# A change to a kernel

A Trainium2 kernel in raw Bass. Each change is traced through the code before it is run; then its result is given, and at the end why.

## The inputs

From the reference program:

~~~python
D_MODEL = 1024
BATCH = 1
SEQ = 256
DEPTH = 2
DEC_BATCH = 8
DEC_SEQ = 8
PAST_LEN = 2048
PAGE_SIZE = 128
D_RNN = D_MODEL
N_RNN_HEADS = 16
RNN_BLOCK = D_RNN // N_RNN_HEADS
RG_CONV_W = 4
RG_C = 8.0
D_CONV = D_MODEL
CC_CONV_W = 31
D_FF = 2816
N_EXPERTS = 8
TOP_K = 2
D_FF_EXPERT = 1408
N_DENSE = (DEPTH + 1) // 2
N_MOE = DEPTH // 2
D_IN = 2 * D_RNN + 2 * D_CONV + 2 * D_MODEL
EPS = 1e-6
kernel_name = "hybrid_rglru_conformer_adaln_moe_step"
_drawn_inputs = setup_inputs
def setup_inputs(seed: int = 0) -> dict:
    key = jax.random.key(seed)
    ks = iter(jax.random.split(key, 48))
    nrm = lambda shape, s: jax.random.normal(next(ks), shape, jnp.float32) * s
    D = D_MODEL
    u = jax.random.uniform(next(ks), (DEPTH, D_RNN), jnp.float32, 0.9, 0.999)
    a0 = u ** (1.0 / RG_C)
    rg_lambda = jnp.log(a0) - jnp.log1p(-a0)
    return {
        "x_prompt": nrm((BATCH, SEQ, D), 1.0),
        "x_sample": nrm((DEC_BATCH, DEC_SEQ, D), 1.0),
        "c_prompt": nrm((BATCH, D), 1.0),
        "c_sample": nrm((DEC_BATCH, D), 1.0),
        "state_rglru_h": nrm((DEPTH, DEC_BATCH, D_RNN), 0.5),
        "state_rglru_conv": nrm((DEPTH, DEC_BATCH, RG_CONV_W - 1, D_RNN), 1.0),
        "state_cconv": nrm((DEPTH, DEC_BATCH, CC_CONV_W - 1, D_CONV), 0.5),
        "ada_w": nrm((DEPTH, D, 6 * D), 0.5 * D ** -0.5),
        "ada_b": nrm((DEPTH, 6 * D), 0.02),
        "norm1_g": 1.0 + nrm((DEPTH, D), 0.02),
        "norm2_g": 1.0 + nrm((DEPTH, D), 0.02),
        "w_in": nrm((DEPTH, D, D_IN), D ** -0.5),
        "rg_conv_w": nrm((DEPTH, RG_CONV_W, D_RNN), RG_CONV_W ** -0.5),
        "rg_conv_b": nrm((DEPTH, D_RNN), 0.02),
        "rg_wa": nrm((DEPTH, N_RNN_HEADS, RNN_BLOCK, RNN_BLOCK), RNN_BLOCK ** -0.5),
        "rg_ba": nrm((DEPTH, D_RNN), 0.02),
        "rg_wx": nrm((DEPTH, N_RNN_HEADS, RNN_BLOCK, RNN_BLOCK), RNN_BLOCK ** -0.5),
        "rg_bx": nrm((DEPTH, D_RNN), 0.02),
        "rg_lambda": rg_lambda,
        "w_branch_a": nrm((DEPTH, D_RNN, D), D_RNN ** -0.5),
        "cc_dw_w": nrm((DEPTH, CC_CONV_W, D_CONV), CC_CONV_W ** -0.5),
        "cc_dw_b": nrm((DEPTH, D_CONV), 0.02),
        "cc_ln_g": 1.0 + nrm((DEPTH, D_CONV), 0.02),
        "cc_ln_b": nrm((DEPTH, D_CONV), 0.02),
        "w_branch_b": nrm((DEPTH, D_CONV, D), D_CONV ** -0.5),
        "b_branch_b": nrm((DEPTH, D), 0.02),
        "w_out": nrm((DEPTH, D, D), D ** -0.5),
        "ffn_w_gate": nrm((N_DENSE, D, D_FF), D ** -0.5),
        "ffn_w_up": nrm((N_DENSE, D, D_FF), D ** -0.5),
        "ffn_w_down": nrm((N_DENSE, D_FF, D), D_FF ** -0.5),
        "moe_router_w": nrm((N_MOE, D, N_EXPERTS), D ** -0.5),
        "moe_router_b": nrm((N_MOE, N_EXPERTS), 0.01),
        "moe_w_gate": nrm((N_MOE, N_EXPERTS, D, D_FF_EXPERT), D ** -0.5),
        "moe_w_up": nrm((N_MOE, N_EXPERTS, D, D_FF_EXPERT), D ** -0.5),
        "moe_w_down": nrm((N_MOE, N_EXPERTS, D_FF_EXPERT, D), D_FF_EXPERT ** -0.5),
        "final_norm_g": 1.0 + nrm((D,), 0.02),
    }
def setup_inputs(seed=0):
    import zlib
    import numpy as np
    out = dict(_drawn_inputs(seed))
    spreads = {}
    factors = {'rg_ba': 8.0, 'rg_bx': 3.862, 'final_norm_g': 2.953}
    for name, (base, spread) in spreads.items():
        noise = np.random.default_rng([zlib.crc32(name.encode()), seed]).standard_normal(out[name].shape)
        drawn = base * np.exp(spread * noise) if base else spread * noise
        out[name] = __import__('jax').numpy.asarray(drawn.astype(out[name].dtype))
    for name, factor in factors.items():
        out[name] = (out[name] * factor).astype(out[name].dtype)
    return out
~~~

## The kernel

This version passes the check below. Parts that the changes do not touch are left out, as marked.

~~~python
from contextlib import ExitStack
import concourse.bass as bass
from concourse import mybir
F32 = mybir.dt.float32
F32R = mybir.dt.float32r
I32 = mybir.dt.int32
ALU = mybir.AluOpType
ACT = mybir.ActivationFunctionType
AX = mybir.AxisListType
P = 128
DEPTH = 2
D = 1024
NT = D // P
TP = 256
NB, TS = 8, 8
T = TP + NB * TS
NSEQ = 1 + NB
KR, KC = 4, 31
PR, PC = KR - 1, KC - 1
XR_W = PR + TP + NB * (PR + TS)
U_W = PC + TP + NB * (PC + TS)
NF = 2816 // P
# ... lines 23 to 41 left out
for _l in range(DEPTH):
    for _name, _w in (("n1g", NT), ("n2g", NT), ("rgw", KR * NT), ("rgb", NT), ("ba", NT), ("bx", NT),
                      ("lam", NT), ("ccw", KC * NT), ("ccb", NT), ("lng", NT), ("lnb", NT), ("bbb", NT),
# ... lines 45 to 58 left out
def build(nc, stream, ada, moe, cols_d, cst_d, wrg_d, x_d, rc_d, cc_d, y_o, h_o, rc_o, cc_o):
    with ExitStack() as ctx:
# ... lines 61 to 63 left out
        def place(name, shape, dt, offset=None):
# ... lines 65 to 67 left out
            if offset is None:
# ... lines 69 to 82 left out
        rstd = place("rstd", [P, T], F32)
# ... lines 84 to 99 left out
        gy = place("gy", [P, NT, T], F32)
        sga = place("sga", [P, NT, T], F32)
        upad = place("upad", [P, NT, U_W], F32)
# ... lines 103 to 106 left out
        xc = place("xc", [P, NT, T], F32)
        sgb = place("sgb", [P, NT, T], F32, o_xc)
        o_a = at[0]
        ab = place("ab", [P, NT, T], F32)
        q_hi = place("q_hi", [P, NT, T], F32R, o_a)
        o_b = at[0]
        bb = place("bb", [P, NT, T], F32)
        q_lo = place("q_lo", [P, NT, T], F32R, o_b)
# ... lines 115 to 145 left out
        def col(name, l, i):
            n = _COL[name, l] if l is not None else _COL[name]
            return cols[:, bass.ds(n + i, 1)]
        def cv(name, l, w):
            n = _COL[name, l] if l is not None else _COL[name]
# ... lines 151 to 162 left out
        tmp_used = sem("tmp_used")
# ... lines 164 to 172 left out
        sq_ready = sem("sq_ready")
        stat_done = sem("stat_done")
        std_ready = sem("std_ready")
        xs_ready = sem("xs_ready")
        hn_ready = sem("hn_ready")
        norm_ready = sem("norm_ready")
# ... lines 179 to 183 left out
        q_ready = sem("q_ready")
        conv_step = sem("conv_step")
        ln_cent = sem("ln_cent")
        ln_act = sem("ln_act")
        v_ready = sem("v_ready")
        m_ready = sem("m_ready")
        dve_c = sem("dve_c")
# ... lines 191 to 216 left out
        x_final = sem("x_final")
        y_out = sem("y_out")
        r_act = sem("r_act")
        def seg(buf, i, hist, off):
            w = hist + TS
            p0 = hist + TP
            prompt = buf[:, i, off:off + TP]
            s = buf[:, i, p0:p0 + NB * w].rearrange("p (b t) -> p b t", b=NB)[:, :, off:off + TS]
            return prompt, s
        def samples(ap):
            return ap[:, TP:T].rearrange("p (b t) -> p b t", b=NB)
        def samples8(buf):
            return buf[:, :, TP:T].rearrange("p i (b t) -> p i b t", b=NB)
        def bc_t(ap):
            return ap.unsqueeze(2).broadcast_to([P, NB, TS])
        def stages(l):
            c = C_LAYER[l]
            return dict(gg=c, xr=c + 16, yr=c + 24, ga=c + 32, ba=c + 40, gb=c + 48, bb=c + 56, wo=c + 64,
                        gu=c + 72, dn=c + 72 + 2 * NF)
        E_OFF = (0, NF - NT)
        T_BASE = (0, 16 + 8 + 8 + 2 * NF + NT)
        T_GU = 32
        CONVS = 2 * NT * (KR + KC)
# ... lines 240 to 245 left out
        def _(e):
# ... lines 247 to 251 left out
            with e.Fori(0, NSLICE // 4 - 1) as g:
# ... lines 253 to 255 left out
            def chunk(c_static, c):
                s = c_static % RING
# ... lines 258 to 261 left out
            def run(c0, n):
                k, r = n // 4, n % 4
                if k:
                    with e.Fori(0, k) as g:
                        for j in range(4):
                            e.wait_ge(lo_ready, g * 4 + (c0 + j - RING + 1))
                            chunk(c0 + j, g * 4 + (c0 + j))
                for j in range(4 * k, n):
                    e.wait_ge(lo_ready, c0 + j - RING + 1)
                    chunk(c0 + j, c0 + j)
            def states(l):
                for i in range(NT):
                    for buf, h, src in ((xrp, PR, rc_d), (upad, PC, cc_d)):
                        e.dma_start(buf[:, i, h + TP:].rearrange("p (b t) -> p b t", b=NB)[:, :, 0:h],
# ... lines 276 to 279 left out
            run(RING, st0["bb"] - RING)
            def store_states(l):
# ... lines 282 to 285 left out
                e.wait_ge(tmp_used, T_BASE[l] + 16)
                e.dma_start(cc_o[l, :, :, 0, :], upad[:, :, TP:TP + PC]).then_inc(out_done, 16)
                for i in range(NT):
                    e.dma_start(cc_o[l, :, i, 1:NSEQ, :], upad[:, i, PC + TP:].rearrange(
                        "p (b t) -> p b t", b=NB)[:, :, TS:TS + PC]).then_inc(out_done, 16)
            store_states(0)
            run(st0["bb"], 8 + 4)
            e.wait_ge(out_done, STORES)
            e.wait_ge(m_ready, NT)
# ... lines 295 to 297 left out
            run(st0["wo"] + 4, 4 + 4)
            e.wait_ge(norm_ready, 2 * NT)
            e.dma_start(adas[1][1][:], ada[NSLICE + 1]).then_inc(ada_landed[1], 16)
            with e.Fori(0, 5) as g:
# ... lines 302 to 309 left out
            run(st1["gg"], 4)
            e.wait_ge(chunk_done, st1["gg"])
            states(1)
            run(st1["gg"] + 4, 72 - 4 - 16)
            store_states(1)
            run(st1["bb"], 16)
# ... lines 316 to 331 left out
            with e.Fori(1, nblk) as b:
# ... lines 333 to 338 left out
            for i in range(NT):
                e.wait_ge(y_out, i + 1)
                e.dma_start(y_o[:, i, :], bb[:, i, :]).then_inc(out_done, 16)
            e.wait_ge(out_done, DEPTH * STORES + 16 * NT)
        @block.gpsimd
        def _(e):
# ... lines 345 to 347 left out
            def low(c_static, c):
                s = c_static % RING
                e.wait_ge(hi_ready, c + 1)
                e.tensor_tensor(wlo[:, s, :], raw[:, s, :], whi[:, s, :].bitcast(F32), ALU.subtract
                                ).then_inc(lo_ready, 1)
            def run(c0, n):
                k = n // 4
                with e.Fori(0, k) as g:
                    for j in range(4):
                        low(c0 + j, g * 4 + (c0 + j))
                for c in range(c0 + 4 * k, c0 + n):
                    low(c, c)
            def pads():
                e.memset(upad[:, :, 0:PC], 0.0).then_inc(pad_ready, 1)
                e.memset(xrp[:, :, 0:PR], 0.0).then_inc(pad_ready, 1)
            for c in range(4):
                low(c, c)
            e.wait_ge(ada_rows, NSLICE)
            pads()
            g1 = stages(1)["gg"]
# ... lines 368 to 370 left out
            run(g1 + 4, NCHUNK - g1 - 4)
            e.wait_ge(routed, 1)
            nblk = e.value_load(nbi[0:1, 0:1], min_val=NE, max_val=NBLK - 1)
            with e.Fori(0, nblk) as b:
                for q in range(2, MPER, 3):
                    e.wait_ge(m_hi, b * MPER + (q + 1))
                    e.tensor_tensor(mlo[:, q % MSPL, :], mraw[:, q % MRAW, :], mhi[:, q % MSPL, :].bitcast(F32),
                                    ALU.subtract).then_inc(m_lo_pool, 1)
        @block.tensor
        def _(e):
            def split_mm(out, w, x2, start, stop):
                e.matmul(out, w[0], x2[0], start=start, stop=False)
                e.matmul(out, w[0], x2[1], start=False, stop=False)
# ... lines 384 to 406 stand in the diff
                for k in range(NT):
                    q = 32 * (k % 4)
                    mm = e.matmul(ps[5][q:q + 32, :], csil[:, k, :], mk[:, k, :], start=k < 4, stop=k >= 4)
                mm.then_inc(ada_rows, 1)
            def turn(s):
                e.wait_ge(row_copied, s + 2)
                e.wait_ge(mod_copied, s + 1)
                for j in range(4):
                    mm = e.matmul(ps[6][:, NSEQ * j:NSEQ * (j + 1)], modrow[:, j * P:(j + 1) * P],
                                  ct("sel", NSEQ), start=True, stop=True)
                mm.then_inc(ada_turned, 1)
            def stat(buf, waits):
                for i in range(NT):
                    if i in waits:
                        e.wait_ge(*waits[i])
# ... lines 422 to 428 stand in the diff
            e.wait_ge(csil_ready, 1)
            with e.Fori(0, NSLICE // 4) as g:
                for slot in range(4):
                    rows(slot, g * 4 + slot, g * 16 + 16, adas[0][slot])
                    turn(g * 4 + slot)
# ... lines 434 to 469 stand in the diff
                            s = cs % RING
# ... lines 471 to 481 stand in the diff
                    with e.Fori(0, 5) as g:
                        for h in range(2):
                            four(g * 8 + 4, h, False)
                            rows(h, g * 2 + (NSLICE + 2 + h), g * 16 + 16 * 5, adas[1][h])
                            turn(g * 2 + (NSLICE + 2 + h))
                    e.wait_ge(evac_done, st["dn"])
                    e.wait_ge(mod_copied, 2 * NSLICE + 1)
                    def down(cs, k, start, stop):
                        s = cs % RING
                        e.wait_ge(lo_ready, k + (st["dn"] + 1))
                        e.wait_ge(tmp_used, k * 2 + (T_GU + 2))
                        for m in range(NT):
                            mm = split_mm(ps[m][:, 0:T], wtile(s, m),
                                          (h_hi[:, bass.ds(k, 1), :].rearrange("p a t -> p (a t)"),
                                           h_lo[:, bass.ds(k, 1), :].rearrange("p a t -> p (a t)")), start, stop)
                        mm.then_inc(chunk_done, 1)
                    for k in range(4):
                        down(st["dn"] + k, k, k == 0, False)
                    with e.Fori(0, 4) as g:
                        for j in range(4):
                            down(st["dn"] + 4 + j, g * 4 + (4 + j), False, False)
# ... lines 503 to 508 stand in the diff
                    mm = e.matmul(ps[0][0:m, t * NE:(t + 1) * NE], bb[:, k, t * P:t * P + m],
                                  cols[:, n:n + NE], start=k == 0, stop=k == NT - 1)
            mm.then_inc(r_pe, 1)
            for t, m in enumerate(TT):
                for i in range(NT):
                    mm = e.transpose(ps[2 + 2 * t + i // 4][0:m, (i % 4) * P:(i % 4 + 1) * P],
                                     bb[:, i, t * P:t * P + m], ident)
            mm.then_inc(r_pe, 1)
            e.wait_ge(r_dve, 2)
            sel = route[:, R_SEL:R_SEL + 24]
            for t in range(4):
                for u in range(3 if t == 0 else t):
                    w = ones[:] if t == 0 or u < t - 1 else ct("tri", P)
# ... lines 522 to 535 left out
            with e.Fori(0, nblk) as b:
# ... lines 537 to 585 left out
            norm(4)
        @block.scalar
        def _(e):
            links = [0]
            def link(ins):
                links[0] += 1
                ins.then_inc(act_c, 1)
                e.wait_ge(act_c, links[0])
            def high(c_static, c):
                s = c_static % RING
                e.wait_ge(raw_landed[s], (c - c_static) * 4 + 16 * (c_static // RING + 1))
                if c_static >= RING:
                    e.wait_ge(chunk_done, c - (RING - 1))
                e.activation(whi[:, s, :], raw[:, s, :], ACT.Copy).then_inc(hi_ready, 1)
            def stage(l, c0, n, evac, t0=None, splits=True):
                def one(c_static, c):
                    e.wait_ge(chunk_done, c + 1)
                    if t0 is not None and c_static - c0_first + t0 >= RING:
                        e.wait_ge(tmp_used, c - c0_first + (t0 - RING + 1))
                    evac(c_static - c0_first, c - c0_first, ps[c_static % RING][:, 0:T]).then_inc(evac_done, 1)
# ... lines 606 to 616 stand in the diff
            def tile(buf, i):
                return buf[:, bass.ds(i, 1), :].rearrange("p a t -> p (a t)")
            def ada_copy(s):
                e.wait_ge(ada_rows, s + 1)
                e.wait_ge(ada_turned, s + 1)
                e.activation(modrow[:], ps[5][:], ACT.Copy).then_inc(row_copied, 1)
            def mod_copy(l, s):
# ... lines 624 to 638 stand in the diff
                    for i in range(NT):
                        e.wait_ge(xs_ready, NT * n + i + 1)
                        e.activation(bb[:, i, :], bb[:, i, :], ACT.Copy, scale=col("fg", None, i)
                                     ).then_inc(y_out, 1)
                    return
                for i in range(NT):
                    e.wait_ge(xs_ready, NT * n + i + 1)
                    e.activation(bb[:, i, 0:TP], bb[:, i, 0:TP], ACT.Identity,
                                 scale=mod[l][:, 24 * k + 8 + i, 0:1], bias=mod[l][:, 24 * k + i, 0:1]
                                 ).then_inc(hn_ready, 1)
            e.sem_inc(row_copied, 1)
            e.sem_inc(mod_copied, 1)
            e.wait_ge(x_in, 48)
            e.wait_ge(const_ready, 3)
            e.activation(csil[:, :, 0:NSEQ], cv("c", None, NT * NSEQ).rearrange("p (k b) -> p k b", b=NSEQ),
                         ACT.Silu).then_inc(csil_ready, 1)
            for l in range(DEPTH):
                link(e.activation(small[:, 0, l, :], cv("lam", l, NT), ACT.Abs))
            for l in range(DEPTH):
                e.activation(small[:, 1, l, :], small[:, 0, l, :], ACT.Exp, scale=-1.0).then_inc(csil_ready, 1)
            with e.Fori(0, NSLICE) as s:
                ada_copy(s)
                mod_copy(0, s)
            for c in range(RING):
                high(c, c)
# ... lines 664 to 670 stand in the diff
                def evac_xr(j, i, p):
                    e.activation(xrp[:, bass.ds(i, 1), PR:PR + TP].rearrange("p a t -> p (a t)"), p[:, 0:TP],
                                 ACT.Copy)
                    return e.activation(sa_of(xrp, i, PR), samples(p), ACT.Copy)
                def sa_of(buf, i, hist):
                    w = hist + TS
# ... lines 677 to 720 stand in the diff
                    gu = lambda j, i, p: e.activation(tmp[:, j % RING, :], p, ACT.Silu if j % 2 == 0 else ACT.Copy)
                    def four(g8, c0):
                        for j in range(4):
                            c = g8 + (c0 + j)
                            e.wait_ge(chunk_done, c + 1)
                            e.wait_ge(tmp_used, c + (T_GU - st["gu"] - RING + 1))
                            gu(j, None, ps[(c0 + j) % RING][:, 0:T]).then_inc(evac_done, 1)
                            high(c0 + j + RING, c + RING)
                    four(0, st["gu"])
                    ada_copy(NSLICE + 1)
                    mod_copy(1, NSLICE + 1)
                    with e.Fori(0, 5) as g:
                        for h in range(2):
                            four(g * 8, st["gu"] + 4 + 4 * h)
                            ada_copy(g * 2 + (NSLICE + 2 + h))
                            mod_copy(1, g * 2 + (NSLICE + 2 + h))
                    with e.Fori(0, NF // 4) as g:
                        for j in range(4):
                            high(st["dn"] + 4 + j, g * 4 + (st["dn"] + 4 + j))
                    for c in range(st["dn"] + 20 + 4, st["dn"] + NF + 4):
                        high(c, c)
                    e.wait_ge(chunk_done, st["dn"] + NF)
                    for m in range(NT):
                        e.wait_ge(tmp_used, T_GU + 2 * NF + m - 3)
# ... lines 745 to 762 left out
            with e.Fori(0, nblk) as b:
# ... lines 764 to 770 left out
                for q in range(MPER):
# ... lines 772 to 777 left out
                    if q == 8:
                        e.wait_ge(wt_done, b + 1)
                        e.wait_ge(sc_done, b * NT + 1)
                        e.activation(wct[:], ps[5][:, 0:T], ACT.Copy).then_inc(wct_ready, 1)
                        e.wait_ge(ht_done, b + 1)
                        for n, (bank, w) in enumerate(((4, 512), (0, 512), (1, 384))):
                            ins = e.activation(hT_hi[:, 4 * n:4 * n + w // P, :].rearrange("p a s -> p (a s)"),
                                               ps[bank][:, 0:w], ACT.Copy)
                        ins.then_inc(hT_hi_ready, 1)
                        gathered(b + 1)
                    if q >= 8:
                        j = q - 8
                        e.wait_ge(m_done, b * MPER + (q + 1))
                        e.activation(yblk[:, j * DW:(j + 1) * DW], ps[(2 + j) % 4][:, 0:DW],
# ... lines 792 to 798 stand in the diff
            def link(ins):
                links[0] += 1
                ins.then_inc(dve_c, 1)
                e.wait_ge(dve_c, links[0])
            def low(n, out, hi, src):
                return e.tensor_tensor(out, src, hi.bitcast(F32), ALU.subtract)
            def bc_tiles(ap, w):
                return ap.unsqueeze(1).broadcast_to([P, NT, w])
            def bc_seq(ap):
                return ap.unsqueeze(3).broadcast_to([P, NT, NB, TS])
            def norm(n, split):
                l, k = n // 2, n % 2
                e.wait_ge(std_ready, (1, 3, 4, 6, 7)[n])
                link(e.reciprocal(rstd[:], std[:]))
                if n == 4:
# ... lines 814 to 834 stand in the diff
                        for src, out in ((pr, dst[:, i, 0:TP]), (sa, samples(dst[:, i, :]))):
                            if k == 0:
                                ins = e.tensor_scalar(out, src, col(w, l, i), col(b, l, i), ALU.mult, ALU.add)
                            else:
                                e.wait_ge(conv_step, conv_n[0] - 3)
                                ins = e.scalar_tensor_tensor(out=out, in0=src, scalar=col(w, l, k * NT + i),
                                                             in1=out, op0=ALU.mult, op1=ALU.add)
                            ins.then_inc(conv_step, 1)
                            conv_n[0] += 1
            def finish_mod(l):
                e.wait_ge(mod_copied, NSLICE * (l + 1) + 1)
                m = mod[l]
                link(e.tensor_tensor(m[:], m[:], cv("adab", l, 48).unsqueeze(2).broadcast_to([P, 48, NSEQ]), ALU.add))
                for k, g in ((8, "n1g"), (32, "n2g")):
# ... lines 849 to 854 left out
            def residual(l, k, i, src, last):
                e.scalar_tensor_tensor(out=x[:, i, 0:TP], in0=src[:, 0:TP], scalar=mod[l][:, k + i, 0:1],
                                       in1=x[:, i, 0:TP], op0=ALU.mult, op1=ALU.add)
                link(e.tensor_tensor(samples(src), samples(src), bc_t(mod[l][:, k + i, 1:]), ALU.mult))
                e.tensor_tensor(samples(x[:, i, :]), samples(x[:, i, :]), samples(src), ALU.add
                                ).then_inc(last, 1)
            e.sem_inc(acc_done, 1)
# ... lines 862 to 870 left out
                link(e.scalar_tensor_tensor(out=lam2[6], in0=lam2[6], scalar=1.0 / (2 * k + 1), in1=lam2[5],
                                            op0=ALU.add, op1=ALU.mult))
            link(e.scalar_tensor_tensor(out=lam2[6], in0=lam2[6], scalar=1.0, in1=lam2[4], op0=ALU.add,
                                        op1=ALU.mult))
            for l in range(DEPTH):
                link(e.tensor_scalar(small[:, 7, l, :], cv("lam", l, NT), -1.0, 0.0, ALU.mult, ALU.max))
            link(e.scalar_tensor_tensor(out=lam2[6], in0=lam2[6], scalar=2.0, in1=lam2[7], op0=ALU.mult,
                                        op1=ALU.add))
            link(e.tensor_scalar(sp8[:].rearrange("p l i -> p (l i)"), lam2[6], -8.0, None, ALU.mult))
            flat = lambda buf: buf[:].rearrange("p i t -> p (i t)")
            for l in range(DEPTH):
                st = stages(l)
                tb, eo = T_BASE[l], E_OFF[l]
                finish_mod(l)
# ... lines 885 to 901 stand in the diff
                if l:
                    e.wait_ge(out_done, STORES * l)
# ... lines 904 to 910 stand in the diff
                e.scalar_tensor_tensor(out=flat(th), in0=flat(xc), scalar=1.0, in1=flat(th), op0=ALU.add,
                                       op1=ALU.mult).then_inc(rg_sq, 1)
                e.wait_ge(rg_root, l + 1)
                link(e.tensor_tensor(flat(bb), flat(bb), flat(th), ALU.mult))
                first = lambda buf: samples8(buf)[:, :, :, 0]
                h9 = hlast[:, :, 1:]
                link(e.tensor_tensor(h9, first(ab), cv("h0", l, NT * NB).rearrange("p (i b) -> p i b", b=NB),
                                     ALU.mult))
                link(e.tensor_tensor(first(bb), first(bb), h9, ALU.add))
                e.memset(first(ab), 0.0).then_inc(dve_c, 1)
                e.memset(ab[:, :, 0], 0.0).then_inc(dve_c, 1)
                links[0] += 2
                e.wait_ge(dve_c, links[0])
                link(e.tensor_tensor_scan(flat(xc), flat(ab), flat(bb), 0.0, ALU.mult, ALU.add))
# ... lines 925 to 945 stand in the diff
                    tm = tmp[:, i % RING, :]
                    link(e.tensor_tensor(tm, tm, sgb[:, i, :], ALU.mult))
                    e.tensor_tensor(sgb[:, i, :], tm, gy[:, i, :], ALU.add).then_inc(tmp_used, 1)
                    e.wait_ge(tmp_used, tb + 16 + i + 1)
                    link(e.tensor_copy(xn_hi[:, i, :], sgb[:, i, :]))
                    low(1, xn_lo[:, i, :], xn_hi[:, i, :], sgb[:, i, :]).then_inc(m_ready, 1)
                for i in range(NT):
                    e.wait_ge(evac_done, st["wo"] - eo + i + 1)
                    residual(l, 16, i, tmp[:, i % RING, :], tmp_used)
                norm(2 * l + 1, l == 0)
                if l == 0:
                    for f in range(NF):
                        e.wait_ge(evac_done, st["gu"] + 2 * f + 2)
                        s = 2 * f % RING
# ... lines 960 to 962 left out
                        low(1, h_lo[:, f, :], h_hi[:, f, :], hf).then_inc(tmp_used, 2)
                    for i in range(NT):
                        e.wait_ge(evac_done, st["dn"] + i + 1)
                        residual(l, 40, i, tmp[:, i % RING, :], tmp_used)
# ... lines 967 to 1045 left out
            def tokens(n):
                e.wait_ge(xg_hi_ready, n + 1)
                for h in range(2):
                    ins = low(1, xg_lo[:, 4 * h:4 * h + 4, :].rearrange("p a s -> p (a s)"),
# ... lines 1050 to 1053 left out
            e.sem_inc(routed, 1)
            nblk = e.value_load(nbi[0:1, 0:1], min_val=NE, max_val=NBLK - 1)
            tokens(0)
            with e.Fori(0, nblk) as b:
                def mlow(q):
                    if q < MPER and q % 3 != 2:
                        e.wait_ge(m_hi, b * MPER + (q + 1))
                        low(1, mlo[:, q % MSPL, :], mhi[:, q % MSPL, :], mraw[:, q % MRAW, :]
# ... lines 1062 to 1070 left out
                for q in range(MPER):
# ... lines 1072 to 1077 left out
                    if q == 8:
                        e.wait_ge(hT_hi_ready, b + 1)
                        for n, (bank, w) in enumerate(((4, 512), (0, 512), (1, 384))):
                            hi = hT_hi[:, 4 * n:4 * n + w // P, :].rearrange("p a s -> p (a s)")
                            lo = hT_lo[:, 4 * n:4 * n + w // P, :].rearrange("p a s -> p (a s)")
                            ins = low(1, lo, hi, ps[bank][:, 0:w])
# ... lines 1084 to 1091 left out
            for i in range(NT):
                e.scalar_tensor_tensor(out=x[:, i, 0:TP], in0=acc[:, i, 0:TP], scalar=mod[1][:, 40 + i, 0:1],
                                       in1=x[:, i, 0:TP], op0=ALU.mult, op1=ALU.add)
            link(e.tensor_tensor(samples8(acc), samples8(acc), bc_seq(mod[1][:, 40:48, 1:]), ALU.mult))
            e.tensor_tensor(samples8(x), samples8(x), samples8(acc), ALU.add).then_inc(x_final, 1)
            e.wait_ge(x_final, 1)
            norm(4, False)
def kernel(**a):
# ... lines 1100 to 1153 left out
    x = np.concatenate([a["x_prompt"].reshape(TP, D), a["x_sample"].reshape(NB * TS, D)])
# ... lines 1155 to 1169 left out
    return (y[:TP].reshape(1, TP, D), y[TP:].reshape(NB, TS, D), h[:, :1], rco[:, :1], cco[:, :1], h[:, 1:],
            rco[:, 1:], cco[:, 1:])
~~~

## The check

Each version is built for the chip and then run in the instruction-level simulator with its race detector on. The run must end, and the outputs must be finite and agree with the reference within bounds. A version can fail by a data race, a semaphore race, a deadlock, NaN or inf, wrong values, a read of memory that it has not written, or a refusal by the build. The simulator fills memory that was never written with NaN and refuses most reads of bytes that still belong to an earlier tile.

## Change 1, to the kernel above

~~~diff
--- before.py
+++ after.py
@@ -384,23 +384,26 @@
                 return e.matmul(out, w[1], x2[0], start=False, stop=stop)
             def wtile(s, u):
                 return whi[:, s, u * P:(u + 1) * P], wlo[:, s, u * P:(u + 1) * P]
-            def main(l, c0, n, xs):
-                def one(c_static, c):
+            def main(l, c0, n, xs, ready=None):
+                def one(c_static, c, ready=None):
                     s = c_static % RING
                     e.wait_ge(lo_ready, c + 1)
                     if c_static - E_OFF[l] >= RING:
                         e.wait_ge(evac_done, c - (E_OFF[l] + 3))
                     for k in range(NT):
+                        if ready is not None:
+                            e.wait_ge(*ready(k))
                         mm = split_mm(ps[s][:, 0:T], wtile(s, k), (xs[0][:, k, :], xs[1][:, k, :]),
                                       k == 0, k == NT - 1)
                     mm.then_inc(chunk_done, 1)
-                if c0 == 0:
-                    for c in range(4):
-                        one(c, c)
-                    c0, n = 4, n - 4
-                with e.Fori(0, n // 4) as g:
-                    for j in range(4):
-                        one(c0 + j, g * 4 + (c0 + j))
+                if ready is not None or n < 4:
+                    for c in range(c0, c0 + min(n, 4)):
+                        one(c, c, ready if c == c0 else None)
+                    c0, n = c0 + 4, n - 4
+                if n > 0:
+                    with e.Fori(0, n // 4) as g:
+                        for j in range(4):
+                            one(c0 + j, g * 4 + (c0 + j))
             def rows(slot, s, n_landed, mk):
                 e.wait_ge(ada_landed[slot], n_landed)
                 e.wait_ge(row_copied, s + 1)
@@ -422,7 +425,7 @@
                     mm = e.matmul(ps[4][:, 0:T], ones[:], buf[:, i, :], start=i == 0, stop=i == NT - 1)
                 mm.then_inc(stat_done, 1)
             def norm(n):
-                stat(ab, {0: (sq_ready, 2 * n + 1), 4: (sq_ready, 2 * n + 2)})
+                stat(ab, {i: (sq_ready, NT * n + i + 1) for i in range(NT)})
             e.sem_inc(ada_turned, 1)
             e.sem_inc(sc_done, 1)
             e.wait_ge(x_in, 48)
@@ -434,36 +437,34 @@
             for l in range(DEPTH):
                 st = stages(l)
                 norm(2 * l)
-                e.wait_ge(norm_ready, NT * (2 * l + 1))
                 xs = (xn_hi, xn_lo)
-                main(l, st["gg"], 32, xs)
+                main(l, st["gg"], 28, xs, lambda k: (norm_ready, NT * 2 * l + k + 1))
                 e.wait_ge(wrg_in, 16 * (l + 1))
                 for i in range(NT):
                     if i % 2 == 0:
-                        e.wait_ge(conv_step, CONVS * l + 2 * KC * 2 + 4 * KR * (i // 2 + 1))
+                        e.wait_ge(conv_step, CONVS * l + 2 * (2 * 2 * KC) + 2 * 2 * KR * (i // 2 + 1))
                     for w in range(2):
                         n = 2 * i + w
                         if n >= 4:
                             e.wait_ge(rg_sig, 2 * NT * l + n - 3)
                         e.matmul(ps[4 + n % 4][:, 0:T], wrg[:, w, i, :], xc[:, i, :], start=True, stop=True
                                  ).then_inc(rg_done, 1)
+                main(l, st["yr"] + 4, 4, xs)
                 main(l, st["ga"], 8, xs)
-                e.wait_ge(q_ready, l + 1)
-                main(l, st["ba"], 8, (q_hi, q_lo))
-                main(l, st["gb"], 8, xs)
+                main(l, st["ba"], 8, (q_hi, q_lo), lambda k: (q_ready, 2 * l + k // 4 + 1))
+                main(l, st["gb"], 2, xs)
                 e.wait_ge(conv_step, CONVS * (l + 1))
                 stat(v, {})
+                main(l, st["gb"] + 2, 4, xs)
                 stat(th, {0: (ln_act, 10 * l + 2)})
-                e.wait_ge(v_ready, 2 * (l + 1))
-                main(l, st["bb"], 8, (q_hi, q_lo))
-                e.wait_ge(m_ready, NT * (l + 1))
-                main(l, st["wo"], 8, xs)
+                main(l, st["gb"] + 6, 2, xs)
+                main(l, st["bb"], 8, (q_hi, q_lo), lambda k: (v_ready, NT * l + k + 1))
+                main(l, st["wo"], 8, xs, lambda k: (m_ready, NT * l + k + 1))
                 norm(2 * l + 1)
                 if l == 0:
                     rows(0, NSLICE, 16 * 4, adas[1][0])
                     turn(NSLICE)
-                    e.wait_ge(norm_ready, 2 * NT)
-                    def four(g8, h, last):
+                    def four(g8, h, first):
                         for j in range(4):
                             cs = st["gu"] + 4 * h + j
                             c = g8 + cs
@@ -471,11 +472,11 @@
                             e.wait_ge(lo_ready, c + 1)
                             e.wait_ge(evac_done, c - 3)
                             for k in range(NT):
+                                if first and j == 0:
+                                    e.wait_ge(norm_ready, NT + k + 1)
                                 mm = split_mm(ps[s][:, 0:T], wtile(s, k), (xn_hi[:, k, :], xn_lo[:, k, :]),
                                               k == 0, k == NT - 1)
                             mm.then_inc(chunk_done, 1)
-                            if j == 1 and not last:
-                                pass
                     four(0, 0, True)
                     rows(1, NSLICE + 1, 16 * 4, adas[1][1])
                     turn(NSLICE + 1)
@@ -503,6 +504,7 @@
                     for k in range(20, NF):
                         down(st["dn"] + k, k, False, k == NF - 1)
             e.wait_ge(hn_ready, 4 * NT)
+            e.wait_ge(norm_ready, 3 * NT + 1)
             for t, m in enumerate(TT):
                 for k in range(NT):
                     n = _COL["wr"] + k * NE
@@ -606,11 +608,11 @@
                     if splits:
                         high(c_static + RING, c + RING)
                 c0_first = c0
-                if t0 == 0 or not splits:
-                    for c in range(c0, c0 + 4):
+                if t0 == 0 or not splits or n < 4:
+                    for c in range(c0, c0 + min(n, 4)):
                         one(c, c)
                     c0, n = c0 + 4, n - 4
-                if n:
+                if n > 0:
                     with e.Fori(0, n // 4) as g:
                         for j in range(4):
                             one(c0 + j, g * 4 + (c0 + j))
@@ -624,15 +626,16 @@
                 e.wait_ge(ada_turned, s + 2)
                 e.activation(mod[l][:, bass.ds((s - NSLICE * l) * 4, 4), :].rearrange("p a b -> p (a b)"),
                              ps[6][:, 0:4 * NSEQ], ACT.Copy).then_inc(mod_copied, 1)
-            def norm(n, split):
+            def square(n, i):
+                if n == 4:
+                    e.wait_ge(x_final, 1)
+                elif n:
+                    e.wait_ge(tmp_used, (0, T_GU, T_BASE[1], T_BASE[1] + T_GU)[n] - (NT - 1 - i))
+                e.activation(ab[:, i, :], x[:, i, :], ACT.Square).then_inc(sq_ready, 1)
+            def norm(n, i0=0):
                 l, k = n // 2, n % 2
-                for h in range(2):
-                    if n == 4:
-                        e.wait_ge(x_final, 1)
-                    elif n:
-                        e.wait_ge(tmp_used, (0, T_GU, T_BASE[1], T_BASE[1] + T_GU)[n] - 4 * (1 - h))
-                    e.activation(ab[:, 4 * h:4 * h + 4, :], x[:, 4 * h:4 * h + 4, :], ACT.Square
-                                 ).then_inc(sq_ready, 1)
+                for i in range(i0, NT):
+                    square(n, i)
                 e.wait_ge(stat_done, (0, 3, 4, 7, 8)[n] + 1)
                 e.activation(std[:], ps[4][:, 0:T], ACT.Sqrt, bias=eps[:], scale=1.0 / D).then_inc(std_ready, 1)
                 if n == 4:
@@ -664,7 +667,7 @@
             for l in range(DEPTH):
                 st = stages(l)
                 tb = T_BASE[l]
-                norm(2 * l, True)
+                norm(2 * l)
                 stage(l, st["gg"], 16,
                       lambda j, i, p: e.activation(tmp[:, j % RING, :], p, ACT.Sigmoid if j % 2 == 0 else ACT.Copy),
                       t0=tb)
@@ -677,44 +680,49 @@
                     row = buf[:, bass.ds(i, 1), hist + TP:hist + TP + NB * w].rearrange("p a w -> p (a w)")
                     return row.rearrange("p (b t) -> p b t", b=NB)[:, :, hist:hist + TS]
                 stage(l, st["xr"], 8, evac_xr)
-                stage(l, st["yr"], 8, lambda j, i, p: e.activation(tile(gy, i), p, ACT.Gelu_apprx_tanh))
+                stage(l, st["yr"], 4, lambda j, i, p: e.activation(tile(gy, i), p, ACT.Gelu_apprx_tanh))
                 for i in range(NT):
                     for w, (buf, b) in enumerate(((ab, "ba"), (bb, "bx"))):
                         n = 2 * i + w
                         e.wait_ge(rg_done, 2 * NT * l + n + 1)
                         e.activation(buf[:, i, :], ps[4 + n % 4][:, 0:T], ACT.Sigmoid, bias=col(b, l, i)
                                      ).then_inc(rg_sig, 1)
-                stage(l, st["ga"], 4, lambda j, i, p: e.activation(tile(sga, i), p, ACT.Sigmoid))
+                stage(l, st["yr"] + 4, 4, lambda j, i, p: e.activation(tile(gy, i + 4), p, ACT.Gelu_apprx_tanh))
                 e.wait_ge(st_ready, 2 * l + 1)
                 e.wait_ge(rg_sig, 2 * NT * (l + 1))
                 for i in range(NT):
                     e.activation(th[:, i, :], ab[:, i, :], ACT.Tanh, scale=sp8[:, l, i:i + 1])
                     ins = e.activation(ab[:, i, :], ab[:, i, :], ACT.Exp, scale=sp8[:, l, i:i + 1])
                 ins.then_inc(rg_exp, 1)
-                stage(l, st["ga"] + 4, 4, lambda j, i, p: e.activation(tile(sga, i + 4), p, ACT.Sigmoid))
+                stage(l, st["ga"], 4, lambda j, i, p: e.activation(tile(sga, i), p, ACT.Sigmoid))
                 e.wait_ge(rg_sq, l + 1)
                 e.activation(th[:], th[:], ACT.Sqrt, scale=-1.0).then_inc(rg_root, 1)
+                stage(l, st["ga"] + 4, 4, lambda j, i, p: e.activation(tile(sga, i + 4), p, ACT.Sigmoid))
                 stage(l, st["ba"], 8, lambda j, i, p: e.activation(tile(gy, i), p, ACT.Copy))
-                stage(l, st["gb"], 8, lambda j, i, p: e.activation(tile(sgb, i), p, ACT.Sigmoid))
+                def gate_b(j0):
+                    stage(l, st["gb"] + j0, 2, lambda j, i, p: e.activation(tile(sgb, i + j0), p, ACT.Sigmoid))
+                gate_b(0)
                 e.wait_ge(stat_done, 4 * l + 2)
                 e.activation(mean[:], ps[4][:, 0:T], ACT.Copy, scale=1.0 / D).then_inc(ln_act, 1)
-                e.wait_ge(ln_cent, 2 * l + 1)
+                gate_b(2)
+                e.wait_ge(ln_cent, (1 + NT) * l + 1)
                 e.activation(th[:], v[:], ACT.Square).then_inc(ln_act, 1)
+                gate_b(4)
                 e.wait_ge(stat_done, 4 * l + 3)
                 e.activation(std[:], ps[4][:, 0:T], ACT.Sqrt, bias=eps[:], scale=1.0 / D).then_inc(std_ready, 1)
-                e.wait_ge(ln_cent, 2 * l + 2)
-                for i in range(NT):
+                gate_b(6)
+                for i in range(NT):
+                    e.wait_ge(ln_cent, (1 + NT) * l + 1 + i + 1)
                     e.activation(v[:, i, :], v[:, i, :], ACT.Silu, scale=col("lng", l, i), bias=col("lnb", l, i)
                                  ).then_inc(ln_act, 1)
                 stage(l, st["bb"], 8, lambda j, i, p: e.activation(tmp[:, j % RING, :], p, ACT.Identity,
                                                                    bias=col("bbb", l, i)), t0=tb + 16)
                 ev_tmp = lambda j, i, p: e.activation(tmp[:, j % RING, :], p, ACT.Copy)
-                if l == 0:
-                    stage(l, st["wo"], 8, ev_tmp, t0=tb + 24)
-                else:
-                    stage(l, st["wo"], 4, ev_tmp, t0=tb + 24)
-                    stage(l, st["wo"] + 4, 4, ev_tmp, t0=tb + 28, splits=False)
-                norm(2 * l + 1, l == 0)
+                stage(l, st["wo"], 4, ev_tmp, t0=tb + 24)
+                for j in range(4):
+                    stage(l, st["wo"] + 4 + j, 1, lambda _, i, p: ev_tmp(j, i, p), t0=tb + 28 + j, splits=l == 0)
+                    square(2 * l + 1, j)
+                norm(2 * l + 1, 4)
                 if l == 0:
                     ada_copy(NSLICE)
                     mod_copy(1, NSLICE)
@@ -792,7 +800,7 @@
                                      ACT.Copy).then_inc(y_ready, 1)
                     if q < MPER - MSPL:
                         mhigh(q + MSPL)
-            norm(4, False)
+            norm(4)
         @block.vector
         def _(e):
             links = [0]
@@ -814,21 +822,25 @@
                     for i in range(NT):
                         e.tensor_tensor(bb[:, i, :], x[:, i, :], rstd[:], ALU.mult).then_inc(xs_ready, 1)
                     return
+                for i in range(NT):
+                    e.tensor_tensor(bb[:, i, 0:TP], x[:, i, 0:TP], rstd[:, 0:TP], ALU.mult).then_inc(xs_ready, 1)
                 link(e.tensor_tensor(bb[:, :, TP:T], x[:, :, TP:T], bc_tiles(rstd[:, TP:T], T - TP), ALU.mult))
                 link(e.tensor_tensor(samples8(bb), samples8(bb), bc_seq(mod[l][:, 24 * k + 8:24 * k + 16, 1:]),
                                      ALU.mult))
                 link(e.tensor_tensor(samples8(bb), samples8(bb), bc_seq(mod[l][:, 24 * k:24 * k + 8, 1:]),
                                      ALU.add))
-                for i in range(NT):
-                    e.tensor_tensor(bb[:, i, 0:TP], x[:, i, 0:TP], rstd[:, 0:TP], ALU.mult).then_inc(xs_ready, 1)
-                if split:
+                if not split:
+                    e.sem_inc(norm_ready, 1)
+                else:
                     for i in range(NT):
                         e.wait_ge(hn_ready, NT * n + i + 1)
                         link(e.tensor_copy(xn_hi[:, i, :], bb[:, i, :]))
                         low(1, xn_lo[:, i, :], xn_hi[:, i, :], bb[:, i, :]).then_inc(norm_ready, 1)
             conv_n = [0]
-            def conv(l, K, pair, srcs, dst, w, b):
+            def conv(l, K, pair, srcs, dst, w, b, between=None):
                 for k in range(K):
+                    if between and k in between:
+                        between[k]()
                     for t in range(2):
                         i = 2 * pair + t
                         pr, sa = seg(srcs, i, K - 1, k)
@@ -885,17 +897,21 @@
                 norm(2 * l, True)
                 if l == 0:
                     e.wait_ge(pad_ready, 2)
-                for i in range(NT):
+                def make_u(i):
                     e.wait_ge(evac_done, st["gg"] - eo + 2 * i + 2)
                     s = 2 * i % RING
                     pr, sa = seg(upad, i, PC, PC)
                     e.tensor_tensor(pr, tmp[:, s, 0:TP], tmp[:, s + 1, 0:TP], ALU.mult)
                     e.tensor_tensor(sa, samples(tmp[:, s, :]), samples(tmp[:, s + 1, :]), ALU.mult
                                     ).then_inc(tmp_used, 2)
+                make_u(0)
+                make_u(1)
                 e.wait_ge(rc_in, 16 * 2 * NT * (l + 1))
                 e.wait_ge(pad_ready, 2 * (l + 1))
-                e.wait_ge(tmp_used, tb + 16)
-                conv(l, KC, 0, upad, v, "ccw", "ccb")
+                e.wait_ge(tmp_used, tb + 4)
+                conv(l, KC, 0, upad, v, "ccw", "ccb", {7 * n: (lambda i=n + 1: make_u(i)) for n in range(1, 5)})
+                e.wait_ge(tmp_used, tb + 12)
+                conv(l, KC, 1, upad, v, "ccw", "ccb", {4: lambda: make_u(6), 11: lambda: make_u(7)})
                 e.wait_ge(evac_done, st["xr"] - eo + NT)
                 for pair in range(NT // 2):
                     conv(l, KR, pair, xrp, xc, "rgw", "rgb")
@@ -904,7 +920,8 @@
                 e.tensor_copy(rclast[:, :, 0, :], xrp[:, :, TP:TP + PR])
                 e.tensor_copy(rclast[:, :, 1:, :], xrp[:, :, PR + TP:].rearrange(
                     "p i (b t) -> p i b t", b=NB)[:, :, :, TS:TS + PR]).then_inc(st_ready, 1)
-                conv(l, KC, 1, upad, v, "ccw", "ccb")
+                e.wait_ge(tmp_used, tb + 16)
+                conv(l, KC, 2, upad, v, "ccw", "ccb")
                 e.wait_ge(rg_exp, l + 1)
                 link(e.tensor_tensor(flat(bb), flat(bb), flat(xc), ALU.mult))
                 link(e.tensor_tensor(flat(xc), flat(ab), flat(ab), ALU.mult))
@@ -925,21 +942,22 @@
                 e.tensor_copy(hlast[:, :, 0], xc[:, :, TP - 1])
                 e.tensor_copy(hlast[:, :, 1:], samples8(xc)[:, :, :, TS - 1]).then_inc(st_ready, 1)
                 e.wait_ge(evac_done, st["yr"] - eo + NT)
-                link(e.tensor_tensor(flat(gy), flat(gy), flat(xc), ALU.mult))
-                link(e.tensor_copy(flat(q_hi), flat(gy)))
-                low(1, flat(q_lo), flat(q_hi), flat(gy)).then_inc(q_ready, 1)
-                conv(l, KC, 2, upad, v, "ccw", "ccb")
+                for h in range(2):
+                    half = lambda buf: buf[:, 4 * h:4 * h + 4, :].rearrange("p i t -> p (i t)")
+                    link(e.tensor_tensor(half(gy), half(gy), half(xc), ALU.mult))
+                    link(e.tensor_copy(half(q_hi), half(gy)))
+                    low(1, half(q_lo), half(q_hi), half(gy)).then_inc(q_ready, 1)
                 conv(l, KC, 3, upad, v, "ccw", "ccb")
                 e.wait_ge(ln_act, 10 * l + 1)
                 e.tensor_tensor(v[:], v[:], bc_tiles(mean[:], T), ALU.subtract).then_inc(ln_cent, 1)
                 e.wait_ge(std_ready, 3 * l + 2)
                 link(e.reciprocal(rstd[:], std[:]))
-                e.tensor_tensor(v[:], v[:], bc_tiles(rstd[:], T), ALU.mult).then_inc(ln_cent, 1)
-                for h in range(2):
-                    e.wait_ge(ln_act, 10 * l + 2 + 4 * (h + 1))
-                    link(e.tensor_copy(q_hi[:, 4 * h:4 * h + 4, :], v[:, 4 * h:4 * h + 4, :]))
-                    low(1, q_lo[:, 4 * h:4 * h + 4, :], q_hi[:, 4 * h:4 * h + 4, :], v[:, 4 * h:4 * h + 4, :]
-                        ).then_inc(v_ready, 1)
+                for i in range(NT):
+                    e.tensor_tensor(v[:, i, :], v[:, i, :], rstd[:], ALU.mult).then_inc(ln_cent, 1)
+                for i in range(NT):
+                    e.wait_ge(ln_act, 10 * l + 2 + i + 1)
+                    link(e.tensor_copy(q_hi[:, i, :], v[:, i, :]))
+                    low(1, q_lo[:, i, :], q_hi[:, i, :], v[:, i, :]).then_inc(v_ready, 1)
                 link(e.tensor_tensor(flat(gy), flat(gy), flat(sga), ALU.mult))
                 for i in range(NT):
                     e.wait_ge(evac_done, st["bb"] - eo + i + 1)
~~~

### Trace

1. Hunks in order.
- PE `main`: optional `ready(k)` wait on the first chunk; a static group of `min(n,4)` when `ready` is given or `n < 4`.
- PE `norm`: `sq_ready` per tile, `NT*n+i+1`.
- PE layer: `gg` 28 chunks; gate matmuls on `ps[4..7]` moved before `yr+4`; new `conv_step` count; `gb` cut 2/4/2 around the two `stat` calls on `ps[4]`; `norm_ready`, `q_ready`, `v_ready`, `m_ready` waited per k.
- PE `four`: per-k `norm_ready`. Router: `norm_ready >= 25`.
- ACT `stage` takes `n < 4`; `square` per tile; sigmoids, `yr+4`, `ga`, `gate_b` reordered; per-tile `ln_cent`; `wo+4+j` interleaved with `square`.
- DVE `norm`: prompt multiplies first, `e.sem_inc(norm_ready, 1)` when not split; `make_u` inside `conv`; conv order; `q_ready` per half; `ln_cent`, `v_ready` per tile.

2. Does `main` keep slots and guards? Within a layer the stage starts are multiples of 4 apart, and `RING` is 4 (`c - 3`, `c0 + 4`). `gg`, layer 0: chunks 0..3 static, then `Fori(0, 6)` over 4..27. `gb+2` with n=4 loops once with c_static = gb+2..gb+5, in layer 0 slots 2,3,0,1, equal to `c % 4`. `gb`, `gb+6` run two static chunks, then n = -2 skips the loop. All 72 chunks appear once, in order.

3. `sq_ready`: each norm now increments 8 times; n=1 gives j=0..3 in the `wo` loop plus `norm(1, 4)` for 4..7. PE waits 8n+i+1: 1..8 for n=0, 33..40 for n=4. `square(1, i)` waits `tmp_used >= 32-(7-i)` = 25+i; `residual` i raises it from 24+i to 25+i. Residual j waits `evac_done >= wo+j+1`, produced four stages earlier, so no cycle. The stage for `wo+4+j` waits `tmp_used >= 28+j-3` = 25+j, the same value. `square` writes `ab`, which aliases `q_hi`; chunk `wo+4` done implies the `bb` matmuls finished, MATMULs completing in program order per the Trainium skill, TensorE page.

4. `conv_step`: DVE order is KC0, KC1, KR0..3, KC2, KC3. One KC pair is 31*2*2 = 124, one KR pair 16. The wait 248+16*(i//2+1) gives 264 for i=0 and 312 for i=6; the total 496+64 = 560 = `CONVS`. `make_u(2..5)` run at k=7,14,21,28, `make_u(6,7)` at k=4,11 of pair 1. `tmp_used` reaches tb+4, tb+12, tb+16 before pairs 0, 1, 2 read `upad` tiles 0-1, 2-3, 4-5. `make_u(i)` needs evacuations up to 2i+2, whose stage waits need `tmp_used >= 2i+1-3`, met by `make_u(i-2)`.

5. Can PE and ACT block each other in the new order? PE after chunk 27 runs gate matmul n, waiting `rg_sig >= n-3`. ACT does `yr` 0..3, each followed by `high(c+4)` needing `chunk_done >= c+1`, then the sigmoids. Both reach that point without a gate result, though they need DVE's `make_u`; the conv path waits for `evac_done >= 24` in layer 0, besides `rc_in` and `pad_ready`. Later ACT waits `rg_sq` after `ga` 0..3; DVE gives it after KC2 and `rg_exp`, with no later evacuation needed. `q_ready` needs `rg_root` and `evac_done >= 32`; both precede. Around `gb`: PE gb,gb+1, stat (2), gb+2..gb+5, stat(th), gb+6,7. ACT gate_b(0), mean, gate_b(2), Square, gate_b(4), Sqrt, gate_b(6). Chunk gb+5 needs `evac_done >= gb+2` from gate_b(0); weights for gb+7 come from gate_b(2). No cycle forms.

6. Bank 4: stat(th) waits `ln_act >= 2`, the Square issued after the mean copy and gated by `ln_cent >= 1`, which follows `ln_act >= 1`. The sigmoid reads of `ps[4..7]` precede stat(v) through `conv_step` = 560, after `rg_exp`. Closed by those waits.

7. Aliases. `sgb` sits on `xc`: gate_b(0) waits chunk gb, after `ba` chunk 0 waited `q_ready >= 2l+2` at k=4, incremented after the linked multiplies that read `xc`. The `ba` evacuation into `gy` follows the same chunk. `q_hi` half 0 overwrites `ab` after the linked scan. The sigmoids write `bb`, last read by the norm's `low`; `gg` chunk 0 waits `norm_ready` up to 16l+8 first. Values: n=0 1..8, n=1 9..16 (`NT+k+1`), n=2 17..24, matching. `ln_cent` is 1+8 per layer: Silu i waits 9l+2+i. `ln_act` 10 per layer, copy i waits 10l+3+i. The per-tile `v * rstd` follows the subtract, waited through `std_ready`, and the Square's read of `v` through the same chain. `xn_hi` rewrites for `wo` follow `evac_done >= bb+1`, after every `gb` chunk.

8. DVE `norm`: prompt columns 0:TP and sample columns TP:T of `bb` are disjoint, so ACT's in-place Identity does not touch the three linked ops; the copies come after those links and `hn_ready`. For n=3 the data order holds: `link` waits `dve_c` for the last add, then the sequencer increments `norm_ready` to 25, and PE waits for it before reading `bb`. The Trainium skill, PSUM page, warns that a sequencer increment is no completion signal; the preceding `wait_ge(dve_c, ...)` supplies completion of the add.

9. Which increments can meet `norm_ready >= 25`? The tail calls `norm(4, False)`, but `if n == 4` returns before the new line, so the total is 25. Increments 17..24 are attached to `low` and must be done before the sequencer increment, else a count of 17..24 could be met by it. PE waited 24 at `gg` of layer 1, and the DVE waited `std_ready >= 6` downstream of that, so the 25th is ordered behind all those waits. The sync wait `norm_ready >= 16` is followed by its own chunk loads that layer 1 needs. Only the 25th increment meets 25.

10. Is `th` safe? Tanh writes after `st_ready >= 2l+1`; whether `th` aliases `xrp` or `upad` is in lines left out. KC2 now follows that increment where KC1 did, reading `upad` and writing `v` tiles 4-5. `store_states` waits `tmp_used >= T_BASE+16`, still the end of `make_u(7)`. KC0 writes `v` earlier than before, after `make_u(1)`; the placement of `v` is not printed. The prompt multiply in `make_u` carries no increment, as printed before, and the following op's increment of 2 marks the pair. In layer 1 the `upad` writes precede `pad_ready` but use columns from PC on, while `pads` writes 0:PC.

11. Layer 1 `wo`: `splits=False` for wo+4..wo+7 gives four static calls without `high`, the same count as before; `ev_tmp(j, ...)` uses slot j, equal to the residual's `i % RING` for i = 4+j. The lambda runs inside its own trip.

12. No count disagrees and no wait cycle was found. The riskiest new access is the router's read of the sample columns of `bb`, closed by `e.wait_ge(norm_ready, 3 * NT + 1)` behind the linked add; next comes `gate_b(0)` writing over `xc`, closed by the `q_ready` wait at k=4. The forecast is a pass, with remaining risk in unprinted placements.

Verdict before the run: it passes the check (chance of passing: 77 in 100).

### Result

The version passed the check.

## Why change 1 passed

A near version failed with a data race:

~~~text
RaceCondition: Single-core race (core 0)
READ(bb_83) without proper synchronization with prior op WRITE(bb_83) which is DVE instruction #1570, but this READ is only synchronized with DVE instructions through #1567.
Prior Instruction I-9999 : DVE TensorTensor wait:S[dve_c]>=203 out=[dt.float32@bb_83_set+256:[[2560, 128], [320, 8], [1, 64]]] in=[dt.float32@bb_83_set+256:[[2560, 128], [320, 8], [1, 64]], dt.float32@mod1_58_set+217:[[432, 128], [9, 8], [1, 8], [0, 8]]] op=AluOpType.add  update:S[dve_c]++1
[cut]
~~~

From that version to this one:

~~~diff
--- before.py
+++ after.py
@@ -505,4 +505,5 @@
                         down(st["dn"] + k, k, False, k == NF - 1)
             e.wait_ge(hn_ready, 4 * NT)
+            e.wait_ge(norm_ready, 3 * NT + 1)
             for t, m in enumerate(TT):
                 for k in range(NT):
@@ -829,5 +830,7 @@
                 link(e.tensor_tensor(samples8(bb), samples8(bb), bc_seq(mod[l][:, 24 * k:24 * k + 8, 1:]),
                                      ALU.add))
-                if split:
+                if not split:
+                    e.sem_inc(norm_ready, 1)
+                else:
                     for i in range(NT):
                         e.wait_ge(hn_ready, NT * n + i + 1)
~~~

The easiest place to break is the router's read of `bb` after the unsplit norm of layer 1. The change moves the prompt multiplies, which carry `xs_ready`, ahead of the three linked ops on the sample columns. In the earlier kernel the links came first, so `xs_ready`, then `hn_ready >= 4 * NT`, covered the sample writes as well. After the move `hn_ready` covers columns 0:TP only, while the router matmuls and transposes read `bb` token tile by token tile, the sample columns TP:T included.

Two lines restore the order: `e.sem_inc(norm_ready, 1)` behind the last `link`, and `e.wait_ge(norm_ready, 3 * NT + 1)` on PE. Three split norms give 24, so only that increment reaches 25. The Trainium skill, PSUM page, states that an increment on a sequencer instruction does not signal completion; here the link's `wait_ge(dve_c, ...)` has already seen the add finish.

The near version lacks both lines. Its message names the write: a DVE add at `bb_83_set+256`, 8 tiles of 64 columns, the `samples8(bb)` add. Its second input, `mod1_58_set+217` (24 * 9 + 1), is `mod[1][:, 24:32, 1:]`, so the add belongs to the unsplit norm n=3. The reader is cut from the message; the only wait that the repair adds stands on PE, ahead of the router's reads of `bb`. The read was synchronized through #1567 against a write at #1570, a gap of three that fits the three linked ops. The rule behind the message: a read on another engine needs a semaphore chain to the write. A chip run: not run.

The trace in hindsight. Steps 8 and 9 decided it: the linked add precedes the sequencer increment, and 8+8+8+1 = 25 matches PE's wait. Step 8 does not state why `hn_ready` alone stopped sufficing; the near version's race shows it.

Step 1 says "`gb` cut 2/4/2 around the two `stat` calls" correctly, and the recounts of 124, 16, 264, 312, 560 and 25+i hold.

Step 2 inferred `RING` = 4 from printed constants; step 10 rested on unprinted placements of `th` and `v` and on the left-out second `pads` call. The pass settles those for the simulator's check only.

To carry over. When the instruction that carries a ready increment is moved ahead of other writes to the same buffer on its engine, list every reader that depends on that increment, also through a second engine's semaphore, and check that each still has a chain to the writes now issued later.
